# A change to a kernel

A Trainium2 kernel in raw Bass. Each change is traced through the code before it is run; then its result is given, and at the end why.

## The inputs

From the reference program:

~~~python
D_MODEL = 1024
BATCH = 1
SEQ = 1024
DEPTH = 1
CHUNK = 64
N_MEM = 256
EPS = 1e-6
GLA_HEADS = 4
GLA_DK = 64
GLA_DV = 128
GLA_WIDTH = GLA_HEADS * GLA_DV
GLA_KW = GLA_HEADS * GLA_DK
GATE_RANK = 16
GATE_TAU = 16.0
SG_WIDTH = D_MODEL - GLA_WIDTH
SG_GROUPS = 4
SG_GROUP_CH = SG_WIDTH // SG_GROUPS
SG_BLOCK = 128
X_HEADS = 4
X_HEAD_DIM = D_MODEL // X_HEADS
D_FF = -(-8 * D_MODEL // (3 * 256)) * 256
OFF_Q = 0
OFF_K = OFF_Q + GLA_KW
OFF_V = OFF_K + GLA_KW
OFF_G = OFF_V + GLA_WIDTH
OFF_A = OFF_G + GLA_WIDTH
OFF_U = OFF_A + GATE_RANK
OFF_SV = OFF_U + SG_WIDTH
D_IN = OFF_SV + SG_WIDTH
kernel_name = "hybrid_gla_gmlp_memxattn_sandwich"
_drawn_inputs = setup_inputs
def setup_inputs(seed: int = 0) -> dict:
    key = jax.random.key(seed)
    ks = jax.random.split(key, 24)
    L = DEPTH
    def w(k, shape, fan_in):
        return jax.random.normal(k, shape, jnp.float32) * (fan_in ** -0.5)
    def gain(k, shape):
        return 1.0 + 0.02 * jax.random.normal(k, shape, jnp.float32)
    def small(k, shape):
        return 0.02 * jax.random.normal(k, shape, jnp.float32)
    return {
        "x": jax.random.normal(ks[0], (BATCH, SEQ, D_MODEL), jnp.float32),
        "mem": jax.random.normal(ks[1], (BATCH, N_MEM, D_MODEL), jnp.float32),
        "norm_mix_pre": gain(ks[2], (L, D_MODEL)),
        "w_in": w(ks[3], (L, D_MODEL, D_IN), D_MODEL),
        "w_gate_up": w(ks[4], (L, GATE_RANK, GLA_KW), GATE_RANK),
        "b_gate": 0.5 + 0.1 * jax.random.normal(ks[5], (L, GLA_KW), jnp.float32),
        "gla_onorm": gain(ks[6], (L, GLA_WIDTH)),
        "sg_ln_g": gain(ks[7], (L, SG_WIDTH)),
        "sg_ln_b": small(ks[8], (L, SG_WIDTH)),
        "w_spatial": 0.5 * w(ks[9], (L, SG_GROUPS, SG_BLOCK, SG_BLOCK), SG_BLOCK),
        "b_spatial": gain(ks[10], (L, SG_GROUPS, SG_BLOCK)),
        "w_out": w(ks[11], (L, GLA_WIDTH + SG_WIDTH, D_MODEL), GLA_WIDTH + SG_WIDTH),
        "norm_mix_post": gain(ks[12], (L, D_MODEL)),
        "norm_x_pre": gain(ks[13], (L, D_MODEL)),
        "norm_mem": gain(ks[14], (L, D_MODEL)),
        "w_xq": w(ks[15], (L, D_MODEL, D_MODEL), D_MODEL),
        "w_xkv": w(ks[16], (L, D_MODEL, 2 * D_MODEL), D_MODEL),
        "w_xo": w(ks[17], (L, D_MODEL, D_MODEL), D_MODEL),
        "norm_x_post": gain(ks[18], (L, D_MODEL)),
        "norm_ffn_pre": gain(ks[19], (L, D_MODEL)),
        "w_ffn_gu": w(ks[20], (L, D_MODEL, 2 * D_FF), D_MODEL),
        "w_ffn_down": w(ks[21], (L, D_FF, D_MODEL), D_FF),
        "norm_ffn_post": gain(ks[22], (L, D_MODEL)),
    }
def setup_inputs(seed=0):
    import zlib
    import numpy as np
    out = dict(_drawn_inputs(seed))
    spreads = {}
    factors = {'gla_onorm': 5.458,
     'sg_ln_g': 8.0,
     'sg_ln_b': 8.0,
     'b_spatial': 5.197,
     'norm_mix_post': 3.613,
     'norm_x_pre': 4.205,
     'norm_mem': 2.992,
     'norm_x_post': 13.821,
     'norm_ffn_pre': 11.247,
     'norm_ffn_post': 22.961}
    for name, (base, spread) in spreads.items():
        noise = np.random.default_rng([zlib.crc32(name.encode()), seed]).standard_normal(out[name].shape)
        drawn = base * np.exp(spread * noise) if base else spread * noise
        out[name] = __import__('jax').numpy.asarray(drawn.astype(out[name].dtype))
    for name, factor in factors.items():
        out[name] = (out[name] * factor).astype(out[name].dtype)
    return out
~~~

## The kernel

This version passes the check below. Parts that the changes do not touch are left out, as marked.

~~~python
from contextlib import ExitStack
import concourse.bass as bass
from concourse import mybir
F32 = mybir.dt.float32
F32R = mybir.dt.float32r
ACT = mybir.ActivationFunctionType
ALU = mybir.AluOpType
AX = mybir.AxisListType
P = 128
EPS = 1e-6
CHUNK = 64
HEADS = 4
# ... lines 13 to 18 left out
def build(nc, x, x_t, mem, mem_t, gains, w_in, w_a, w_gate_up, b_gate, sg_ln_g, sg_ln_b,
# ... lines 20 to 23 left out
    KT, TT, MT = D // P, T // P, NM // P
    CW = 512
    GW = HEADS * DV
    KW = HEADS * DK
    DFF = w_ffn_down.shape[1]
    FT = DFF // P
    FP = FT // 2
    XD = D // HEADS
    assert T == 1024 and D == 1024 and NM == 256 and XD == 256 and FT == 22
    w_xqT = w_xq[0]
    w_gu, w_down = w_ffn_gu, w_ffn_down[0]
# ... lines 35 to 37 left out
    h_dram = {name: nc.dram_tensor("hidden_" + name, [FP, P, CW], F32, kind="Internal").ap()
              for name in ("a11", "a12", "a21", "a22", "s1", "s2", "s3", "s4")}
    wd_dram = nc.dram_tensor("down_sums", [FP, P, 4, CW], F32, kind="Internal").ap()
# ... lines 41 to 48 left out
    def raw_no(p):
        return p % NRAW_DEEP if p < DEEP else (p - DEEP) % NRAW
    def raw_uses(p):
        return sum(raw_no(q) == raw_no(p) for q in range(p))
    def raw_before(p):
        return max((q for q in range(p) if raw_no(q) == raw_no(p)), default=None)
    def splits(p):
        return p + 1
    NSPLIT = splits(NPIECE - 1)
    SEQ = [("p1", 0), ("p2", 0), ("p1", 1), ("p2", 1)]
    SEQ += [("p5", 0), ("p5", 1), ("p6", 0), ("p6", 1)]
    SEQ += [("p3", 0), ("p7", 0), ("p3", 1), ("p4", 0), ("p7", 1)]
    for i in range(2, FT - 1):
        SEQ += [("p1", i), ("p5", i), ("p2", i), ("p6", i), ("p4", i - 1), ("p3", i), ("p7", i)]
# ... lines 63 to 68 stand in the diff
    A_OF = {"p1": "a11", "p2": "a12", "p6": "s2", "p5": "s1", "p7": "s3", "p3": "s4", "p4": "a22"}
    B_OF = {"p5": 0, "p7": 1, "p4": 2, "p6": 3}
    PAIRS = len(DOWN) * FP
    def pair_in_ring(m):
        return m < PAIRS - FP
    ORDER = []
    for m in range(PAIRS - FP):
        ORDER.append(m)
        if m >= 8 and m % 5 == 0 and PAIRS - FP + m // 5 - 2 < PAIRS:
            ORDER.append(PAIRS - FP + m // 5 - 2)
    assert sorted(ORDER) == list(range(PAIRS))
    POS = {m: n for n, m in enumerate(ORDER)}
    STEPS = []
    for name, b in CHUNKS:
# ... lines 83 to 99 left out
    def free_count(n, who):
        return sum(freed_by(s) == who for s in STEPS[:n + 1])
    TR_AT = {n: [] for n in range(len(STEPS) + LAG)}
    for t in range(TT):
        TR_AT[SNO["u", 0, t] + LAG].append(("mix", t))
        TR_AT[SNO["wo", 1, t] + LAG].append(("xn2", t))
        TR_AT[SNO["s", 1, t] + LAG].append(("probs", t))
        TR_AT[SNO["o", 1, t] + LAG].append(("xn3", t))
# ... lines 108 to 113 left out
    TR_PAIR = [0 if kind == "mix" else (i + 1) % 2 if kind == "xn3" else (n + 1) % 2 for n, (kind, i) in enumerate(TRS)]
    SPLIT_AT = {n: [] for n in range(len(STEPS))}
    for c, (name, b) in enumerate(CHUNKS):
# ... lines 117 to 125 left out
        for j, s in enumerate(at):
            SPLIT_AT[SNO[s]].append(4 * c + j)
# ... lines 128 to 134 left out
    def squares(job):
        return sum(j[0] != "ln" for j in JOBS[:JNO[job] + 1])
# ... lines 137 to 139 left out
    def stage_uses(no, m):
        return sum(stage_no(q) == no for q in range(m))
    XHS = [(n, t) for n in ("xn2", "xn3") for t in range(TT)]
    XHNO = {g: n for n, g in enumerate(XHS)}
    ctx = ExitStack()
    with ctx:
        base = (nc.sbuf_base + 63) // 64 * 64
        K = 1024
        at = {}
        pos = base
        for name, size in (("act_hi", 32 * K), ("act_lo", 32 * K), ("w_hi", 32 * K), ("w_lo", 32 * K),
                           ("raw", 12 * K), ("resid", 32 * K), ("half", 16 * K), ("tok", 8 * K),
# ... lines 152 to 180 left out
        half = place("half", [P, TT, CW], F32, at["half"])
        memT_hi = place("memT_hi", [P, KT, NM], F32R, at["half"])
        memT_lo = place("memT_lo", [P, KT, NM], F32R, at["half"] + 8 * K)
        raw_a = place("raw_a", [P, KT, RANK], F32, at["half"])
# ... lines 185 to 192 left out
        stage_b = place("stage_b", [P, 3, CW], F32, at["half"] + 8 * K)
# ... lines 194 to 201 left out
        NVEC = sum(w for _, w in VECTORS)
# ... lines 203 to 217 left out
        top = little("top", [P, 2, 2])
        den = little("den", [P, 2, 2])
        wraw = [[place("wraw0", [P, 2, CW], F32, at["raw"]), place("wraw1", [P, 2, CW], F32, at["raw"] + 4 * K)],
                [place("wraw2", [P, 2, CW], F32, at["resid"] + 16 * K), place("wraw3", [P, 2, CW], F32, at["tok"])]]
        gain_pre = place("gain_pre", [P, D], F32, at["raw"] + 8 * K)
        t2 = [place(f"t2_{i}", [P, CW], F32, at["gain"] + 2 * i * K) for i in range(2)]
        sums12_hi = place("sums12_hi", [P, 4, KT, P], F32R, at["half"])
        sums34_hi = place("sums34_hi", [P, KT, CW], F32R, at["w_hi"])
        sums34_lo = place("sums34_lo", [P, KT, CW], F32R, at["w_lo"])
        p1b = [spare[:, :], wsT[:, :, :].rearrange("p a b -> p (a b)")]
        ffn = place("ffn", [P, 16, CW], F32, at["resid"])
        u2b, p5b = [ffn[:, i, :] for i in (10, 11)], [ffn[:, i, :] for i in (12, 13, 14)]
        g1b = [ffn[:, i, :] for i in (15, 0)]
# ... lines 231 to 236 stand in the diff
                   place("last_hi1", [P, 3, 2, CW], F32R, at["w_hi"])]
        last_lo = [place("last_lo0", [P, 8, 2, CW], F32R, at["act_lo"]),
                   place("last_lo1", [P, 3, 2, CW], F32R, at["w_lo"])]
        c1x = place("c1x", [P, 2, 4, CW], F32, at["half"])
        c11, c12 = ([c1x[:, i, 2 * h:2 * h + 2, :] for h in range(2)] for i in range(2))
        c22 = [place("c22a", [P, 2, CW], F32, at["w_hi"] + 12 * K)[:, :, :],
               place("c22b", [P, 2, CW], F32, at["w_lo"] + 12 * K)[:, :, :]]
# ... lines 244 to 251 stand in the diff
                return act_hi[:, k, lo], act_lo[:, k, lo]
            if kind == "p2":
                return act_hi[:, 4 + k, lo], act_lo[:, 4 + k, lo]
            if kind == "p4":
                return act_hi[:, 4 + k, up], act_lo[:, 4 + k, up]
            if kind == "p5":
                return sums12_hi[:, :, k, :], act_hi[:, k, up].rearrange("p (a n) -> p a n", a=4)
            if kind == "p6":
                return sums12_hi[:, :, 4 + k, :], act_lo[:, k, up].rearrange("p (a n) -> p a n", a=4)
            o = 0 if kind == "p7" else 4
            return sums34_hi[:, o + k, :], sums34_lo[:, o + k, :]
        def b_of(kind, i):
            if kind == "p6":
                return t2[i % 2][:, :]
            return gate_up(i, {"p1": 2, "p2": 3, "p3": 1, "p5": 2, "p7": 0, "p4": 3}[kind])
        def pair_at(m, hi):
            if pair_in_ring(m):
                s = (NPROD + 2 * m) % RING
                return (w_hi if hi else w_lo)[:, 1, s:s + 2, :]
            k = m - (PAIRS - FP)
            return (last_hi if hi else last_lo)[k // 8][:, k % 8, :, :]
        ps = ctx.enter_context(nc.psum_tensor("ps", [P, 8, CW], F32))
        Z, TR, U, O = 3, 4, 6, 7
        SUF = TR
        def kv_psum(rows, c, pr):
            return ps[rows, (U, TR + 1)[c], pr * P:(pr + 1) * P]
        def o_psum(rows, h):
            return ps[rows, (O, TR)[h % 2], (h // 2) * DV:(h // 2 + 1) * DV]
        def a_psum(t):
            return ps[:, (TR + 1, U)[t % 2], 0:P]
        def z_psum(t):
            return ps[:, (Z, O)[t % 2], 0:KW]
# ... lines 284 to 290 stand in the diff
            return 6 + i % 2
        XX, YY = (4, 5, 2, 3), (0, 1, 6, 7)
# ... lines 293 to 299 stand in the diff
        x_back = [sem(f"x_back{i}") for i in range(TT)]
        stored, out_stored = [sem(f"stored{i}") for i in range(9)], sem("out_stored")
        consts = sem("consts")
        columns_landed, mem_landed = sem("columns_landed"), [sem(f"mem_landed{i}") for i in range(2)]
        mem_hi, mem_lo = sem("mem_hi"), sem("mem_lo")
        mem_cols_ready, mem_rows_turned, mem_rows_ready = (sem("mem_cols_ready"), sem("mem_rows_turned"),
                                                           sem("mem_rows_ready"))
        k_scaled, k_hi, k_lo = sem("k_scaled"), sem("k_hi"), sem("k_lo")
        xt_landed, xt_hi, xt_lo = [sem(f"xt_landed{k}") for k in range(KT)], sem("xt_hi"), sem("xt_lo")
        ws_landed, ws_ready = sem("ws_landed"), sem("ws_ready")
        hi_split, lo_split = sem("hi_split"), sem("lo_split")
        squared, rstd_ready, xh_ready = sem("squared"), sem("rstd_ready"), sem("xh_ready")
        tr_done, tr_hi, tr_lo = sem("tr_done"), sem("tr_hi"), sem("tr_lo")
        mm_done, free_act, free_dve = sem("mm_done"), sem("free_act"), sem("free_dve")
# ... lines 314 to 317 left out
        suf_done, suf_read, kdec_ready = sem("suf_done"), sem("suf_read"), sem("kdec_ready")
# ... lines 319 to 327 left out
        s1_ready, s2_ready, s34_ready = sem("s1_ready"), sem("s2_ready"), sem("s34_ready")
        ring_hi, ring_lo, prod = sem("ring_hi"), sem("ring_lo"), sem("prod")
# ... lines 330 to 334 left out
        wd_landed, wd_summed, wd_stored = sem("wd_landed"), sem("wd_summed"), sem("wd_stored")
        pair_landed = [sem(f"pair_landed{i}") for i in range(4)]
        c_part, c21_done = {c: sem("part_" + c) for c in ("p1", "p2", "p6", "p5", "p7", "p3")}, sem("c21_done")
# ... lines 338 to 351 left out
        def bank(n, w=CW):
            return ps[:, n % MM_BANKS, 0:w]
        def tr_source(g):
# ... lines 355 to 357 left out
            elif kind == "probs":
                return [half[:, i, h * P:(h + 1) * P] for h in range(4)] + \
# ... lines 360 to 409 left out
        def _(sp):
# ... lines 411 to 432 left out
            for p in range(2, NPIECE):
# ... lines 434 to 443 left out
                        sp.wait_ge(stored[no], 16 * stage_uses(no, 32))
                    sp.dma_start(gain[:, 0:GW], sg_ln_g[0:1, :].broadcast_to([P, GW])).then_inc(gains_landed, 16)
                    sp.dma_start(gain[:, GW:D], sg_ln_b[0:1, :].broadcast_to([P, GW])).then_inc(gains_landed, 16)
                if p == 4 * CNO[("wo", 0)] + 3:
                    sp.wait_ge(ln_ready, TT)
                    sp.dma_start(gain[:, :], norm_mix_post[0:1, :].broadcast_to([P, D])).then_inc(gains_landed, 16)
                c, j = divmod(p, 4)
                if c in (CNO[("wo", 1)], CNO[("s", 0)]):
                    for t in ((2 * j - 2, 2 * j - 1) if c == CNO[("wo", 1)] else (2 * j + 6, 2 * j + 7)):
                        if 0 <= t < TT:
                            sp.wait_ge(tr_done, TRNO["mix", t] + 1)
                            sp.dma_start(resid[:, t, :], xd[t]).then_inc(x_back[t], 16)
                if p == 4 * CNO[("o", 0)] + 3:
# ... lines 457 to 464 stand in the diff
            gu_load(0, 1)
            gu_load(0, 0)
            for t in range(TT):
                if t == TT - 1:
                    sp.wait_ge(s2_ready, 1)
                    gu_load(1, 0)
                    sp.wait_ge(tr_done, TRNO["xn3", TT - 2] + 1)
                    gu_load(1, 1)
# ... lines 473 to 495 stand in the diff
                if n < 2:
                    sp.wait_ge(ring_lo, PNO["p4", FT - 2] + 1)
                elif n < 4:
                    sp.wait_ge(ring_lo, PNO["p4", FT - 1] + 1)
                else:
                    sp.wait_ge(ring_lo, NPROD + 2 * (n - 4) + 2)
                a = A_OF[kind]
                if a == "a11":
                    sp.wait_ge(u2_stored[k % 2], 16 * (k // 2 + 1))
                elif a == "a12":
                    sp.wait_ge(u2_stored[(k + FP) % 2], 16 * ((k + FP) // 2 + 1))
                elif a == "a22":
                    sp.wait_ge(p5_stored[(k + FP) % 3], 16 * ((k + FP) // 3 + 1))
# ... lines 509 to 513 left out
                if kind in B_OF:
                    sp.wait_ge(wd_stored, 32 * (k + 1))
                    b = wd_dram[k][:, B_OF[kind], :]
                else:
                    b = wdk[int(kind == "p2" or kind == "p3"), k][:, int(kind == "p3"), :]
                sp.dma_start(pairs[n % 4][:, 1, :], b).then_inc(pair_landed[n % 4], 16)
            for n, m in enumerate(ORDER):
                pair_load(n)
                if m >= PAIRS - FP:
                    continue
                if m == 2 * FP:
                    sp.wait_ge(prod, NPROD + FP)
                    sp.wait_ge(h1_done, FT)
                    sp.wait_ge(pool_sums, 3 * FP)
                    for s, n in ((u2_stored[0], FP), (u2_stored[1], FP), (p5_stored[0], 8), (p5_stored[1], 7),
                                 (p5_stored[2], 7), (r_stored, 2 * FP), (s_stored, 2 * FP), (wd_stored, 2 * FP)):
                        sp.wait_ge(s, 16 * n)
                if 2 * FP < m <= 2 * FP + TT:
                    t = m - 2 * FP - 1
# ... lines 533 to 541 left out
        def _(pool):
# ... lines 543 to 619 left out
            for i in range(FT):
                u2, p5 = u2b[i % 2], p5b[i % 3]
                if i < FP:
# ... lines 623 to 627 left out
                k = i - FP
# ... lines 629 to 655 left out
        def _(act):
# ... lines 657 to 686 left out
            def tr_evac(g):
                n = TRNO[g]
                act.wait_ge(tr_done, n + 1)
                if g[0] == "xn3":
# ... lines 691 to 719 left out
            def evac(n):
# ... lines 721 to 753 left out
                elif kind == "v":
# ... lines 755 to 757 left out
                    nc.scalar.activation(decay[:, t, :], ps[:, SUF, KW:KW + 4], ACT.Exp,
                                         scale=1.0 / GATE_TAU).then_inc(suf_read, 1)
# ... lines 760 to 764 left out
                    nc.scalar.activation(half[:, t, :], bank(n), ACT.Copy,
# ... lines 766 to 775 left out
                elif kind == "sv":
# ... lines 777 to 779 left out
                    nc.scalar.activation(half[:, t, :], bank(n), ACT.Gelu_apprx_tanh,
# ... lines 781 to 794 left out
                elif kind == "s":
                    act.wait_ge(top_ready, 8 * b + t + 1)
                    dst = half[:, t, :] if b == 0 else tok[:, t % 2, 0:CW]
# ... lines 798 to 800 left out
                        ins = nc.scalar.activation(dst[:, h * NM:(h + 1) * NM], bank(n)[:, h * NM:(h + 1) * NM],
                                                   ACT.Exp, bias=top[:, t % 2, h:h + 1], scale=XD ** -0.5,
                                                   accum_out=den[:, t % 2, h:h + 1])
                        if h:
                            ins.then_inc(free_act, 1)
                        else:
                            ins.then_inc(exp_ready, 1)
            def new_tile(kind, t):
                act.wait_ge(resid_ready, t + 1 + (TT if kind == "o" else 0))
                square((kind + "_x", t), [resid[:, t, 0:CW], resid[:, t, CW:D]])
            def ring_in(n):
                kind, i = SEQ[n]
                if n >= RING:
                    act.wait_ge(prod, n - RING + 1)
# ... lines 815 to 821 stand in the diff
            def pair_in(n):
                m = ORDER[n]
                act.wait_ge(pair_landed[n % 4], 32 * (n // 4 + 1))
                if not pair_in_ring(m):
                    act.wait_ge(prod, NPROD)
                elif m < 4:
                    act.wait_ge(prod, NPROD + 2 * m + 2 - RING)
                else:
                    act.wait_ge(prod, NPROD + m - 3)
                nc.scalar.activation(pair_at(m, True), pairs[n % 4], ACT.Copy).then_inc(ring_hi, 2)
            def sum1_in(t):
                act.wait_ge(s1_sum, t - 3)
                act.wait_ge(resid_ready, TT + (4 if t < 7 else 8))
                nc.scalar.activation(sums12_hi[:, t - 4, 0:4, :], resid[:, t, 0:CW].rearrange("p (a n) -> p a n", a=4),
# ... lines 836 to 846 left out
            def gu_evac(n):
                kind, i = SEQ[n]
                act.wait_ge(prod, n + 1)
                if kind == "p1":
                    if i >= 2:
                        act.wait_ge(h0_done, i - 1)
                    nc.scalar.activation(p1b[i % 2], ps[:, x_bank(i), :], ACT.Copy).then_inc(p1_done, 1)
                elif kind == "p5":
                    if i < 3:
                        act.wait_ge(s2_ready, 4)
                    else:
                        act.wait_ge(p5_stored[i % 3], 16 * (i // 3))
                    if i - 3 >= FP:
                        act.wait_ge(pool_sums, 3 * (i - 3 - FP) + 2)
                    nc.scalar.activation(p5b[i % 3], ps[:, y_bank(i), :], ACT.Copy).then_inc(p5_done, 1)
                elif kind == "p6":
                    if i >= 2:
                        act.wait_ge(u2_stored[i % 2], 16 * (i // 2))
                    if i - 2 >= FP:
                        act.wait_ge(pool_sums, 3 * (i - 2 - FP) + 3)
                    nc.scalar.activation(u2b[i % 2], ps[:, x_bank(i), :], ACT.Copy).then_inc(u2_done, 1)
                    act.wait_ge(g0_done, i + 1)
                    nc.scalar.activation(p1b[i % 2], p1b[i % 2], ACT.Silu).then_inc(silu0_done, 1)
                elif kind == "p4":
                    if i >= 2:
                        act.wait_ge(h1_done, i - 1)
                    nc.scalar.activation(g1b[i % 2], ps[:, x_bank(i), :], ACT.Silu).then_inc(silu1_done, 1)
            def dn_copy(kind):
                act.wait_ge(prod, NPROD + FP * (DOWN.index(kind) + 1))
# ... lines 876 to 902 left out
            for n in range(len(STEPS)):
# ... lines 904 to 931 left out
                for kind, t in TR_AT[n]:
                    if kind == "xn3" and t >= 4:
                        sum1_in(t)
                        sum2_in(t)
            tr_evac(("xn3", 6))
# ... lines 937 to 939 left out
            sum1_in(6)
            sum2_in(6)
            new_tile("o", 7)
            ring_in(4)
            for t in (4, 5, 6):
                sum34_in(t)
            tr_evac(("xn3", 7))
            sum1_in(7)
            ring_in(5)
            gu_evac(0)
            sum2_in(7)
            ring_in(6)
            gu_evac(2)
# ... lines 953 to 959 stand in the diff
                elif (n + RING - NPROD) % 2:
                    pair_in((n + RING - NPROD) // 2)
            for m in range(PAIRS):
                kind = DOWN[m // FP]
                if m % FP == FP - 1 and kind in ("p1", "p6", "p5"):
                    dn_copy(kind)
                if m + 4 in POS and pair_in_ring(m + 4):
                    n = POS[m + 4]
                    pair_in(n)
                    if n + 1 < PAIRS and not pair_in_ring(ORDER[n + 1]):
                        pair_in(n + 1)
            for t in range(TT):
                h, j = divmod(t, 4)
                if h == 0:
                    act.wait_ge(c_part["p2"], 2)
                    act.wait_ge(c_part["p3"], 2)
                    square(("ffn_y", t), [c11[j // 2][:, j % 2, :], c12[j // 2][:, j % 2, :]], p1b[0])
                if t == 3:
                    act.wait_ge(c_part["p7"], 2)
# ... lines 979 to 986 left out
        def _(dve):
# ... lines 988 to 992 left out
            def xh(g):
                kind, t = g
                job = {"xn2": ("wo_x", t), "xn3": ("o_x", t)}[kind]
# ... lines 996 to 1000 left out
                elif kind == "xn3":
                    dve.wait_ge(tr_done, TRNO["probs", TT - 2 + t] + 1)
                if kind == "xn3":
# ... lines 1004 to 1008 left out
            def tr_evac(g):
                n = TRNO[g]
                if g[0] == "xn3":
# ... lines 1012 to 1052 left out
            def residual(kind, t):
# ... lines 1054 to 1058 left out
                for h, src in enumerate((half_of(t) if kind == "o" else half[:, t, :], spare[:, :])):
# ... lines 1060 to 1080 left out
            def evac(n):
# ... lines 1082 to 1099 left out
                elif kind == "v":
                    dve.wait_ge(suf_read, t + 1)
# ... lines 1102 to 1120 left out
                elif kind == "sv":
                    dve.wait_ge(free_act, free_count(n, "act"))
                    hv = half[:, t, :]
# ... lines 1124 to 1144 left out
                elif kind in ("wo", "o"):
# ... lines 1146 to 1151 left out
                    dst = half[:, t, :]
# ... lines 1153 to 1162 left out
                elif kind == "s":
# ... lines 1164 to 1170 left out
                    def probs():
                        dve.wait_ge(free_act, free_count(n, "act"))
                        link(nc.vector.reciprocal(den[:, t % 2, :], den[:, t % 2, :]))
                        dst = half[:, t, :] if b == 0 else tok[:, t % 2, 0:CW]
# ... lines 1175 to 1184 left out
            def scan(t):
                dve.wait_ge(u_done, t + 1)
                if t == 0:
                    dve.wait_ge(consts, 7)
                if t >= 2:
                    dve.wait_ge(o_done, t - 1)
                if t:
                    dve.wait_ge(state_ready, t)
                for c in range(2):
                    for pr in range(2):
                        prev = state[:, (t + 1) % 2, 1, pr, :] if c == 0 else state[:, t % 2, 0, pr, :]
                        ins = nc.vector.scalar_tensor_tensor(
                            out=state[:, t % 2, c, pr, :], in0=prev, scalar=decay[:, t, 2 * pr + c:2 * pr + c + 1],
                            in1=kv_psum(slice(0, P), c, pr), op0=ALU.mult, op1=ALU.add)
                        if (c, pr) != (1, 1):
                            link(ins)
                ins.then_inc(state_ready, 1)
            def ring_out(n):
                kind, i = SEQ[n]
                dve.wait_ge(ring_hi, n + 1)
                nc.vector.tensor_tensor(w_lo[:, 1, n % RING, :], b_of(kind, i),
                                        w_hi[:, 1, n % RING, :].bitcast(F32), ALU.subtract).then_inc(ring_lo, 1)
            def pair_out(n):
                m = ORDER[n]
                dve.wait_ge(ring_hi, NPROD + 2 * n + 2)
                nc.vector.tensor_tensor(pair_at(m, False), pairs[n % 4], pair_at(m, True).bitcast(F32),
                                        ALU.subtract).then_inc(ring_lo, 2)
            def sum1_out(t):
                up = slice(t * P, (t + 1) * P)
                dve.wait_ge(s1_hi, t - 3)
                nc.vector.tensor_tensor(act_hi[:, 0:4, up], resid[:, t, 0:CW].rearrange("p (a n) -> p a n", a=4),
                                        sums12_hi[:, t - 4, 0:4, :].bitcast(F32), ALU.subtract).then_inc(s1_ready, 1)
            def sum2_out(t):
                up = slice(t * P, (t + 1) * P)
                dve.wait_ge(s2_hi, t - 3)
                nc.vector.tensor_tensor(act_lo[:, 0:4, up], resid[:, t, CW:D].rearrange("p (a n) -> p a n", a=4),
                                        sums12_hi[:, t - 4, 4:8, :].bitcast(F32), ALU.subtract).then_inc(s2_ready, 1)
            def sum34_out(t):
                j = t - 4
                cols = slice(j * P, (j + 1) * P)
                dve.wait_ge(s34_hi, j + 1)
                nc.vector.tensor_tensor(sums34_lo[:, :, cols], resid[:, j, :].rearrange("p (a n) -> p a n", a=8),
# ... lines 1227 to 1233 stand in the diff
                nc.vector.tensor_tensor(gate_up(i, 0), gate_up(i, 1), gate_up(i, 0),
                                        ALU.subtract).then_inc(t_done[i % 2], 1)
            def gu_sum2(i):
                dve.wait_ge(t_done[i % 2], 4 * (i // 2) + 1)
                nc.vector.tensor_tensor(t2[i % 2][:, :], gate_up(i, 1), gate_up(i, 2), ALU.subtract).then_inc(t_done[i % 2], 1)
            def gu_sum4(i):
                dve.wait_ge(t_done[i % 2], 4 * (i // 2) + 3)
                nc.vector.tensor_tensor(gate_up(i, 3), gate_up(i, 3), t2[i % 2][:, :], ALU.subtract).then_inc(t_done[i % 2], 1)
            def gu_add(n):
                kind, i = SEQ[n]
                if kind == "p2":
                    dve.wait_ge(prod, n + 1)
                    dve.wait_ge(p1_done, i + 1)
                    nc.vector.tensor_tensor(p1b[i % 2], ps[:, z_bank(i), :], p1b[i % 2], ALU.add).then_inc(g0_done, 1)
                elif kind == "p3":
# ... lines 1249 to 1255 left out
                elif kind == "p7":
# ... lines 1257 to 1259 left out
                elif kind == "p4":
# ... lines 1261 to 1263 left out
            def wd_sum(k, s):
                if s == 0:
                    dve.wait_ge(wd_landed, 32 * (k + 1))
                    nc.vector.tensor_tensor(wd[0], wd[1], wd[0], ALU.subtract).then_inc(wd_summed, 1)
                    nc.vector.tensor_tensor(wd[1], wd[3], wd[1], ALU.subtract).then_inc(wd_summed, 1)
                    return
                dve.wait_ge(wd_summed, 4 * k + 2)
                nc.vector.tensor_tensor(wd[3], wd[3], wd[0], ALU.subtract).then_inc(wd_summed, 1)
                dve.wait_ge(wd_summed, 4 * k + 3)
                nc.vector.tensor_tensor(wd[2], wd[2], wd[3], ALU.subtract).then_inc(wd_summed, 1)
            def dn_add(kind):
                dve.wait_ge(prod, NPROD + FP * (DOWN.index(kind) + 1))
                before, banks, c = {"p2": ("p1", YY, c11), "p7": ("p5", XX, c22), "p3": ("p6", YY, c12)}[kind]
# ... lines 1277 to 1292 left out
                fs = slice(4 * b, 4 * b + 4)
                nc.vector.tensor_tensor(kv_lo[:, fs, :], k_raw[:, fs, :], kv_hi[:, fs, :].bitcast(F32),
                                        ALU.subtract).then_inc(k_lo, 1)
            def xt_split(k):
                dve.wait_ge(xt_hi, XT_NO[k] + 1)
                nc.vector.tensor_tensor(act_lo[:, k, :], xT_raw[:, k, :], act_hi[:, k, :].bitcast(F32),
                                        ALU.subtract).then_inc(xt_lo, 1)
            dve.wait_ge(columns_landed, 16)
            for h in range(2):
                dve.wait_ge(mem_hi, h + 1)
                fs = slice(4 * h, 4 * h + 4)
                nc.vector.tensor_tensor(memT_lo[:, fs, :], memT_raw[:, fs, :], memT_hi[:, fs, :].bitcast(F32),
                                        ALU.subtract).then_inc(mem_lo, 1)
                split(h)
# ... lines 1307 to 1312 stand in the diff
                new = n > 0 and STEPS[n - 1][:2] in (("wo", 1), ("o", 1))
                then = evac(n - 1) if kv or new else None
                if new:
                    then()
                    then = None
                for g in TR_AT[n]:
                    tr_evac(g)
                if n > 0 and not kv and not new:
                    then = evac(n - 1)
                for p in SPLIT_AT[n]:
                    split(p)
                if n == len(STEPS) - 1:
                    ring_out(0)
# ... lines 1326 to 1333 stand in the diff
                    dve.wait_ge(consts, 1)
                    dve.wait_ge(rstd_ready, JNO["mem", 1] + 1)
                    for t in range(MT):
                        nc.vector.tensor_scalar(mem_cols[:, t, :], ident[:, :], 0.0, mem_rstd[:, t:t + 1],
                                                ALU.mult, ALU.add).then_inc(mem_cols_ready, 1)
                if n == 5:
                    dve.wait_ge(mem_rows_turned, 1)
                    nc.vector.tensor_copy(mem_rows, ps[:, TR, 0:NM]).then_inc(mem_rows_ready, 1)
                    keys_scaled(0)
                if n == 6:
                    keys_out(0)
                if n == 9:
                    keys_scaled(1)
                if n == 10:
# ... lines 1348 to 1366 left out
                for kind, t in TR_AT[n]:
                    if kind == "xn3" and t >= 4:
                        sum1_out(t)
                        sum2_out(t)
            tr_evac(("xn3", 6))
# ... lines 1372 to 1375 left out
            xh(("xn3", 7))
            gu_sum2(0)
            ring_out(4)
            sum34_out(4)
            tr_evac(("xn3", 7))
            sum2_out(7)
            ring_out(6)
            gu_sum3(1)
            gu_sum2(1)
            ring_out(7)
            for t in (5, 6, 7):
                sum34_out(t)
            ring_out(8)
            gu_sum4(0)
# ... lines 1390 to 1397 stand in the diff
                        ring_out(e)
                    if SEQ[e][0] == "p1":
                        gu_sum1(SEQ[e][1])
                        gu_sum3(SEQ[e][1])
                        gu_sum2(SEQ[e][1])
                    elif SEQ[e][0] == "p2":
                        gu_sum4(SEQ[e][1])
                elif (e - NPROD) % 2:
                    pair_out((e - NPROD) // 2)
            def final(t):
                h, j = divmod(t, 4)
                one = ps[:, XX[j], :] if h else c11[j // 2][:, j % 2, :]
                two = (c22 if h else c12)[j // 2][:, j % 2, :]
# ... lines 1411 to 1425 left out
            for m in range(PAIRS):
                kind = DOWN[m // FP]
                if m % FP == FP - 1 and kind in ("p2", "p7", "p3"):
# ... lines 1429 to 1443 left out
        def _(pe):
# ... lines 1445 to 1449 left out
            def transposes(g):
                kind, i = g
                n = TRNO[g]
                before = [m for m in range(n) if TR_PAIR[m] == TR_PAIR[n]]
                if before:
                    pe.wait_ge(tr_lo, 2 * before[-1] + 2)
                if kind == "xn2" and TR_PAIR[n]:
                    pe.wait_ge(mix_ready, TT)
                if kind in ("xn2", "xn3"):
                    pe.wait_ge(xh_ready, XHNO[kind, i] + 1)
                elif kind == "mix":
                    pe.wait_ge(mix_ready, i + 1)
                    pe.wait_ge(gla_ready, i + 1)
                elif kind == "probs":
                    pe.wait_ge(probs_ready, TT + i + 1)
                for j, s in enumerate(tr_source(g)):
                    bank_ = TR + 2 * TR_PAIR[n] + j // 4
                    ins = nc.tensor.transpose(ps[:, bank_, (j % 4) * P:(j % 4 + 1) * P], s, ident[:, :])
                ins.then_inc(tr_done, 1)
            def linear(n, t, w=CW, off=0):
                c = chunk_of(STEPS[n])
                s = c % 2
                for k in range(KT):
# ... lines 1473 to 1477 left out
                    if n == len(STEPS) - 1 and k == 3:
                        transposes(("xn3", 6))
# ... lines 1480 to 1493 left out
            for n, (kind, b, t) in enumerate(STEPS):
# ... lines 1495 to 1498 left out
                if kind == "v":
                    pe.wait_ge(loga_ready, t + 1)
                    if t:
                        pe.wait_ge(suf_read, t)
                    lg = resid[:, t, 0:KW]
                    nc.tensor.matmul(ps[:, SUF, 0:KW], later[:, :], lg, start=True, stop=True)
                    for pr in range(2):
                        ins = nc.tensor.matmul(ps[:, SUF, KW + 2 * pr:KW + 2 * pr + 2],
                                               resid[:, t, pr * P:(pr + 1) * P], inchunk[:, :], start=True, stop=True)
                    ins.then_inc(suf_done, 1)
                if kind == "g" or (kind, t) == ("sv", 0):
                    if kind == "sv" or t:
                        o = t - 1 if kind == "g" else TT - 1
                        pe.wait_ge(state_ready, o + 1)
                        if o:
                            pe.wait_ge(gla_ready, o)
                        for cc in range(2):
                            for h in range(HEADS):
                                hp = slice(DK * (h % 2), DK * (h % 2) + DK)
                                cs = CW + KW + P * (h // 2) + CHUNK * cc
                                ins = nc.tensor.matmul(o_psum(slice(CHUNK * cc, CHUNK * (cc + 1)), h),
                                                       resid[hp, o, cs:cs + CHUNK],
                                                       state[hp, o % 2, cc, h // 2, :], start=True, stop=True)
                        ins.then_inc(o_done, 1)
                if kind == "g":
                    pe.wait_ge(kdec_ready, t + 1)
                    pe.wait_ge(free_act, free_count(SNO["v", 0, t], "act"))
                    if t:
                        pe.wait_ge(state_ready, t)
                    for cc in range(2):
                        cp = slice(CHUNK * cc, CHUNK * (cc + 1))
                        for h in range(HEADS):
                            hp = slice(DK * (h % 2), DK * (h % 2) + DK)
                            ins = nc.tensor.matmul(kv_psum(hp, cc, h // 2),
                                                   resid[cp, t, CW + h * DK:CW + (h + 1) * DK],
                                                   half[cp, t, h * DV:(h + 1) * DV], start=True, stop=True)
# ... lines 1535 to 1540 left out
                if kind == "u":
# ... lines 1542 to 1548 left out
                    for h in range(HEADS):
                        ins = nc.tensor.matmul(sg_psum(t, h), wsT[:, h, :],
                                               half[:, t, h * P:(h + 1) * P], start=True, stop=True)
# ... lines 1552 to 1615 left out
            def product(n):
                kind, i = SEQ[n]
                pe.wait_ge(ring_lo, n + 1)
                x, y, z = x_bank(i), y_bank(i), z_bank(i)
                if kind == "p1":
                    if i == 0:
                        pe.wait_ge(tr_lo, 2 * (TRNO["xn3", 3] + 1))
# ... lines 1623 to 1627 left out
                elif kind == "p5":
                    if i == 0:
                        pe.wait_ge(s1_ready, 4)
                        pe.wait_ge(tr_lo, 2 * (TRNO["xn3", 6] + 1))
# ... lines 1632 to 1645 left out
                elif kind == "p3":
                    if i == 0:
                        pe.wait_ge(s34_ready, 4)
                    pe.wait_ge(p5_done, i + 1)
                elif kind == "p7":
                    pe.wait_ge(u2_done, i + 1)
                else:
                    pe.wait_ge(up1_done, i + 1)
                b = {"p2": z, "p5": y, "p3": y}.get(kind, x)
                s = n % RING
                dst = ps[:, b, :]
                if kind in ("p5", "p6"):
                    dst = dst.rearrange("p (a n) -> p a n", a=4)
                for k in range(4):
                    fs = slice(k * P, (k + 1) * P)
# ... lines 1661 to 1670 stand in the diff
                kind = DOWN[q]
                hi, lo = pair_at(m, True), pair_at(m, False)
                ts = slice(j * P, (j + 1) * P)
                return three(ps[:, (XX, YY)[q % 2][j], :], (hi[:, 0, ts], lo[:, 0, ts]), (hi[:, 1, :], lo[:, 1, :]),
                             k == 0 and kind in ("p1", "p2", "p5"), last, kind in ("p6", "p7", "p4", "p3"))
            for m in range(PAIRS - FP):
                q, k = divmod(m, FP)
                kind = DOWN[q]
                pe.wait_ge(ring_lo, NPROD + 2 * POS[m] + 2)
                if k == 0:
                    if kind == "p1":
                        pe.wait_ge(g0_done, FT)
                    elif kind == "p2":
                        pe.wait_ge(silu1_done, FT)
                        pe.wait_ge(up0_done, FT)
                    else:
                        pe.wait_ge(c_part[{"p6": "p1", "p5": "p2", "p7": "p6", "p3": "p5"}[kind]], 2)
                for j in range(4):
                    ins = down(m, j, k == FP - 1)
                ins.then_inc(prod, 1)
            pe.wait_ge(c_part["p7"], 2)
            for js in ((0, 1), (2,), (3,)):
                for m in range(PAIRS - FP, PAIRS):
                    pe.wait_ge(ring_lo, NPROD + 2 * POS[m] + 2)
# ... lines 1695 to 1701 left out
def kernel(**inputs):
# ... lines 1703 to 1719 left out
    for name in _INS:
# ... lines 1721 to 1728 left out
        args.append(nc.dram_tensor(f"in_{name}", a.shape, _mybir.dt.from_np(a.dtype), kind="ExternalInput").ap())
    shape = inputs["x"].shape
    args.append(nc.dram_tensor("out_y", shape, _mybir.dt.float32, kind="ExternalOutput").ap())
# ... lines 1732 to 1734 left out
~~~

## The check

Each version is built for the chip and then run in the instruction-level simulator with its race detector on. The run must end, and the outputs must be finite and agree with the reference within bounds. A version can fail by a data race, a semaphore race, a deadlock, NaN or inf, wrong values, a read of memory that it has not written, or a refusal by the build. The simulator fills memory that was never written with NaN and refuses most reads of bytes that still belong to an earlier tile.

## Change 1, to the kernel above

~~~diff
--- before.py
+++ after.py
@@ -63,6 +63,7 @@
     i = FT - 1
     SEQ += [("p1", i), ("p5", i), ("p2", i), ("p6", i), ("p3", i), ("p7", i), ("p4", i - 1), ("p4", i)]
     PNO = {p: n for n, p in enumerate(SEQ)}
+    WD_LAG = 2
     NPROD = len(SEQ)
     T_OF = {"p5": 1, "p7": 2, "p6": 3, "p4": 4}
     DOWN = ["p1", "p2", "p6", "p5", "p7", "p3", "p4"]
@@ -231,6 +232,7 @@
         s2b, s4b, r11, r21 = (ffn[:, i, :] for i in (1, 2, 3, 6))
         wdh = [place("wd0", [P, 2, CW], F32, at["tok"] + 4 * K), ffn[:, 4:6, :]]
         wd = [wdh[i // 2][:, i % 2, :] for i in range(4)]
+        wraw.append([wdh[1], wdh[0]])
         pair3 = place("pair3", [P, 2, CW], F32, at["tok"] + 4 * K)
         pairs = [v[:, :, :] for v in (wraw[0][0], wraw[0][1], wraw[1][1], pair3)]
         last_hi = [place("last_hi0", [P, 8, 2, CW], F32R, at["act_hi"]),
@@ -244,8 +246,12 @@
         gain_post = place("gain_post", [P, D], F32, at["raw"] + 8 * K)
         def half_of(t):
             return half[:, t if t < 4 else 6 + t % 2, :]
+        def gu_set(i):
+            return 2 if i == 2 else i % 2
+        def gu_uses(i):
+            return sum(gu_set(j) == gu_set(i) for j in range(i + 1))
         def gate_up(i, q):
-            return wraw[i % 2][q // 2][:, q % 2, :]
+            return wraw[gu_set(i)][q // 2][:, q % 2, :]
         def a_of(kind, k):
             lo, up = slice(0, CW), slice(CW, T)
             if kind == "p1":
@@ -284,7 +290,7 @@
         def sg_psum(t, h):
             return ps[:, (U, O)[t % 2], h * P:(h + 1) * P]
         def x_bank(i):
-            return (i + 1) % 2
+            return i % 2
         def z_bank(i):
             return 2 + i % 2
         def y_bank(i):
@@ -293,7 +299,7 @@
         def sem(name):
             return ctx.enter_context(nc.semaphore(name))
         raw_landed = [sem(f"raw_landed{i}") for i in range(NRAW_DEEP)]
-        gu_landed = [[sem(f"gu_landed{i}{h}") for h in range(2)] for i in range(2)]
+        gu_landed = [[sem(f"gu_landed{i}{h}") for h in range(2)] for i in range(3)]
         small_landed, part_landed = sem("small_landed"), sem("part_landed")
         gains_landed = sem("gains_landed")
         tok_landed = [sem(f"tok_landed{i}") for i in range(2)]
@@ -457,8 +463,8 @@
                     sp.wait_ge(resid_ready, TT)
                     sp.dma_start(gain[:, :], norm_x_post[0:1, :].broadcast_to([P, D])).then_inc(gains_landed, 16)
             def gu_load(i, half):
-                sp.dma_start(wraw[i % 2][half][:, :, :],
-                             w_gu[i, half].rearrange("p (a n) -> p a n", a=2)).then_inc(gu_landed[i % 2][half], 16)
+                sp.dma_start(wraw[gu_set(i)][half][:, :, :],
+                             w_gu[i, half].rearrange("p (a n) -> p a n", a=2)).then_inc(gu_landed[gu_set(i)][half], 16)
             sp.wait_ge(lo_split, splits(NPIECE - 2))
             sp.dma_start(gain_pre[:, :], norm_ffn_pre[0:1, :].broadcast_to([P, D])).then_inc(pre_landed, 16)
             sp.wait_ge(lo_split, splits(NPIECE - 1))
@@ -473,23 +479,25 @@
                 sp.wait_ge(resid_ready, TT + t + 1)
                 sp.dma_start(x_dram[t], resid[:, t, :]).then_inc(x_back[t], 16)
             sp.wait_ge(tr_done, TRNO["xn3", TT - 1] + 1)
+            gu_load(2, 1)
+            sp.wait_ge(s34_ready, 3)
+            gu_load(2, 0)
             sp.dma_start(gain_post[:, :], norm_ffn_post[0:1, :].broadcast_to([P, D])).then_inc(post_landed, 16)
             wdk = w_down.rearrange("(h k p) (g n) -> h k p g n", h=2, p=P, g=2)
-            for i in range(FT):
-                if i + 2 < FT:
-                    sp.wait_ge(ring_lo, PNO["p4", i] + 1)
-                    gu_load(i + 2, 1)
-                    gu_load(i + 2, 0)
-                if i == 0:
-                    sp.wait_ge(s34_ready, 4)
-                elif i <= FP:
-                    sp.wait_ge(wd_summed, 4 * i)
+            for i in range(1, FT):
+                sp.wait_ge(ring_lo, PNO["p4", i] + 1)
+                for j in (3, 4) if i == 1 else (i + 2,) if 2 < i < FT - 2 else ():
+                    gu_load(j, 1)
+                    gu_load(j, 0)
+                k = i - WD_LAG
+                if 0 < k <= FP:
+                    sp.wait_ge(wd_summed, 4 * k)
                     for h in range(2):
-                        sp.dma_start(wd_dram[i - 1][:, 2 * h:2 * h + 2, :], wdh[h][:, :, :]).then_inc(wd_stored, 16)
-                    sp.wait_ge(wd_stored, 32 * i)
-                if i < FP:
+                        sp.dma_start(wd_dram[k - 1][:, 2 * h:2 * h + 2, :], wdh[h][:, :, :]).then_inc(wd_stored, 16)
+                    sp.wait_ge(wd_stored, 32 * k)
+                if 0 <= k < FP:
                     for h in range(2):
-                        sp.dma_start(wdh[h][:, :, :], wdk[h, i]).then_inc(wd_landed, 16)
+                        sp.dma_start(wdh[h][:, :, :], wdk[h, k]).then_inc(wd_landed, 16)
             def pair_load(n):
                 m = ORDER[n]
                 kind, k = DOWN[m // FP], m % FP
@@ -815,7 +823,7 @@
                 else:
                     act.wait_ge(mm_done, LAST[CNO[("o", 0)]] + 1)
                 if kind in ("p1", "p2", "p3"):
-                    act.wait_ge(gu_landed[i % 2][int(kind != "p3")], 16 * (i // 2 + 1))
+                    act.wait_ge(gu_landed[gu_set(i)][int(kind != "p3")], 16 * gu_uses(i))
                 else:
                     act.wait_ge(t_done[i % 2], 4 * (i // 2) + T_OF[kind])
                 nc.scalar.activation(w_hi[:, 1, n % RING, :], b_of(kind, i), ACT.Copy).then_inc(ring_hi, 1)
@@ -953,7 +961,12 @@
             ring_in(7)
             sum34_in(7)
             for n in range(NPROD):
-                if n not in (0, 2):
+                if n == 3:
+                    gu_evac(4)
+                    gu_evac(5)
+                elif n == 5:
+                    gu_evac(6)
+                elif n not in (0, 2, 4, 6):
                     gu_evac(n)
                 if n + RING < NPROD:
                     ring_in(n + RING)
@@ -1227,7 +1240,7 @@
                                         sums34_hi[:, :, cols].bitcast(F32), ALU.subtract).then_inc(s34_ready, 1)
             def gu_sum1(i):
                 for h in range(2):
-                    dve.wait_ge(gu_landed[i % 2][h], 16 * (i // 2 + 1))
+                    dve.wait_ge(gu_landed[gu_set(i)][h], 16 * gu_uses(i))
                 nc.vector.tensor_tensor(gate_up(i, 2), gate_up(i, 0), gate_up(i, 2),
                                         ALU.subtract).then_inc(t_done[i % 2], 1)
             def gu_sum3(i):
@@ -1307,6 +1320,8 @@
             split(2)
             split(3)
             for n in range(len(STEPS)):
+                if STEPS[n][0] == "g":
+                    scan(STEPS[n][2])
                 if n >= 2 and STEPS[n - 2][:2] in (("wo", 1), ("o", 1)):
                     xh(("xn2" if STEPS[n - 2][0] == "wo" else "xn3", STEPS[n - 2][2]))
                 kv = n > 0 and STEPS[n - 1][0] in ("xk", "xv")
@@ -1326,8 +1341,6 @@
                     ring_out(1)
                     gu_sum1(0)
                     gu_sum3(0)
-                if STEPS[n][:2] == ("g", 0):
-                    scan(STEPS[n][2])
                 if n in XT_AT:
                     xt_split(XT_AT[n])
                 if n == 2:
@@ -1390,8 +1403,9 @@
             gu_sum4(1)
             for n in range(NPROD):
                 gu_add(n)
-                if SEQ[n][0] in ("p4", "p7") and SEQ[n][1] - int(SEQ[n][0] == "p7") in range(FP):
-                    wd_sum(SEQ[n][1] - int(SEQ[n][0] == "p7"), int(SEQ[n][0] == "p7"))
+                k = SEQ[n][1] - int(SEQ[n][0] == "p7") - WD_LAG
+                if SEQ[n][0] in ("p4", "p7") and k in range(FP):
+                    wd_sum(k, int(SEQ[n][0] == "p7"))
                 e = n + RING
                 if e < NPROD:
                     if e > 8:
@@ -1661,10 +1675,10 @@
                     ins = three(dst, (w_hi[:, 1, s, fs], w_lo[:, 1, s, fs]), a_of(kind, k),
                                 k == 0 and kind in ("p1", "p2", "p5"), k == 3,
                                 kind in ("p6", "p7", "p4", "p3"))
+                    if n == 3 and k == 0:
+                        transposes(("xn3", 7))
                 ins.then_inc(prod, 1)
             for n in range(NPROD):
-                if n == 3:
-                    transposes(("xn3", 7))
                 product(n)
             def down(m, j, last):
                 q, k = divmod(m, FP)
~~~

### Trace

1. The hunks in order.
 - `WD_LAG = 2` is a new constant.
 - `wraw` gains a third set `[wdh[1], wdh[0]]`: half 0 is `ffn[:, 4:6, :]`, half 1 is `wd0` at tok+4K.
 - `gu_set`/`gu_uses` replace `i % 2` and `i // 2 + 1`.
 - `x_bank` swaps PSUM banks 0 and 1.
 - `gu_landed` grows to three pairs of semaphores.
 - `gu_load` uses `gu_set`.
 - SP loads tile 2 early, loads tiles 3 and 4 together, and moves the down-weight traffic two trips later.
 - ACT `ring_in` takes the new counts, and the ACT loop moves `gu_evac(4)`, `(5)` and `(6)` forward.
 - DVE `gu_sum1` takes the new counts, `scan` moves to the loop head, and `wd_sum` lags by 2.
 - PE `transposes(("xn3", 7))` moves inside product 3, after k = 0.

2. Counts. `gu_set` gives 0,1,2,1,0,1 for i = 0..5. `gu_uses` gives 1,1,1,2,2,3; the last tile, i = 21, is the 11th use of set 1, target 176. Set 0 holds 0,4,6,...,20, ten uses, last target 160. Loads: 0, 1, 2 come before the loop; i = 1 issues 3 and 4; `2 < i < FT - 2` gives i = 3..19 and loads 5..21. Each tile is loaded once, in rising order per set, and each half has its own semaphore, so the counts agree. `t_done[i % 2]` keeps four increments per tile in the same parity order.

3. Can a set be overwritten while in use? SEQ indices: p4 0 is 11, p4 1 is 17, p1 3 is 20, p4 2 is 24. Tiles 3 and 4 wait for `ring_lo` ≥ 18, so p4 0 and p4 1, the last reads of sets 0 and 1, are past both ACT and DVE. Tile 5 waits for p4 3 (index 31, count 32), and p1 5 is index 34. Tile 21 waits for p4 19. The `SEQ` tail keeps p4 20 and p4 21 last, and `pair_load` still waits for them before reusing `wraw[0]` and `wraw[1]`. This closes.

4. Is the memory of set 2 free at the early load? Half 1 is tok slot 1. `gu_load(2, 1)` follows `sp.wait_ge(tr_done, TRNO["xn3", TT - 1] + 1)`; the existing `gu_load(1, 1)` takes tok slot 0 after xn3 6, which fits two alternating token slots. Half 0 is bytes 8K..12K of resid, row j = 2. `sum34_out(6)` is the third increment of `s34_ready`; it reads `resid[:, 2, :]` after ACT's `s34_hi`. A count of 3 therefore covers row 2, and row 3 is not touched. The lines of DVE's in-place sums are left out; the DVE read printed here comes after them.

5. Does the wd load collide with set 2? At i = 2, `k = 0`, SP has waited for `ring_lo` ≥ 25, which covers p4 2, the last reader of tile 2. SEQ puts p3 2 and p7 2 at 18 and 19, before 24. DVE `wd_sum(0, 0)` runs at n = 24 and waits for `wd_landed` 32; `wd_sum(0, 1)` runs at p7 3, n = 26. SP at i = 3 waits for `wd_summed` 4, stores, waits for `wd_stored` 32, then loads k = 1. The last store is k = 11 at i = 13, inside range(1, 22). The memory is ordered.

6. Could SP's waiting now starve the ring? `w_hi` is 32 KiB, and with two halves of 2 KiB columns the ring holds 8 slots. SP at i = 3 loads tile 5 before it waits for `wd_summed` 4. DVE supplies that at n = 26, before `ring_out(34)`, and needs nothing beyond tile 4 until then. `ring_lo` ≥ 32 is met by DVE at n = 23. Later trips repeat this seven indices on. There is no cycle.

7. ACT order. Before the loop it evacuates 0 and 2. At n = 3 it waits for `prod` 5 and 6 before `ring_in(11)`; products 4 and 5 use slots 4 and 5, filled before the loop. At n = 5 `gu_evac(6)` needs `prod` 7 and `g0_done` 1; DVE gives the latter at n = 1. Tile 2's `ring_in(13)` follows. The dropped `gu_evac(3)` held only a wait on `prod`, since p2 has no evacuation branch. The `s2_ready` 4 guard still precedes the first writes of `p5b` and `u2b`.

8. Does the moved transpose break product 3? Product 3 is p2 1 in bank 3. `TR_PAIR` for xn3 7 is (7+1)%2 = 0, banks 4 and 5. The Trainium skill's PSUM page limits a first-matmul clear to its own bank, so the group open in bank 3 keeps its bits. Product 3 reads the `lo` columns of `act_hi`, not those tile 7 fills. ACT waits for `tr_done` before `gu_evac(0)`, yet products 0 to 2 are not blocked by that wait: their first uses of the banks precede any evacuation in these buffers. `ring_out(4)` precedes DVE's `tr_evac(("xn3", 7))`, and the `ring_lo` count runs in SEQ order, so the slot of product 3 is ready earlier.

9. Does `scan` at the loop head wait for something DVE does later? At g, t it needs `u_done` t+1; PE needs `kdec_ready` t+1, `state_ready` t and, for the outputs, `gla_ready` t-1. The step list is left out, but `for name, b in CHUNKS` and the sv 0 branch with `TT - 1` indicate chunk order. Then before g 0 comes v 7, and v 0 was evacuated long before. For a middle t = 4, scan 3 and the evacuation of g 2 belong to the previous iteration; for t = 7, likewise 6 and 5. `o_done` t-1 comes from PE's step g, t-1. An interleaved v/g order would deadlock; the storage of v per tile in `half[:, t, :]` speaks against it.

10. Is bank 0 free when p1 0 first writes it? Projections use `n % MM_BANKS`, and Z = 3 fits three banks. PE's wait for `xh_ready` of xn3 6 inside the last step shows that the outputs of o 5 and o 6 were consumed; only o 7's two banks, one for each half, may still be read by DVE. `ring_out(0)` comes too early to order the read of o 7's second half. Whether that half sits in bank 0 depends on the step total, and the waits in product's p1 and p2 branches are also left out, so no collision follows from what is printed. Later, x-bank names in PE, ACT and DVE all go through `x_bank`, and evacuations follow it.

11. Weighing: no certain fault is found. The riskiest new access is the load of tile 2's half 0 over resid row 2, closed by `sp.wait_ge(s34_ready, 3)`. The remaining risk is the swapped first bank against the last projection's reader, then the step order behind `scan`. The forecast is that the kernel passes.

Verdict before the run: it passes the check (chance of passing: 64 in 100).

### Result

The version failed with a data race.

~~~text
PsumBankConflict: PSUM bank conflict (core 0): PE WRITE(ps) and the earlier Activation READ(ps) both use PSUM bank 4, partitions 0-31, and nothing orders them: the earlier instruction is Activation instruction #218 and engine PE is only synchronized with Activation instructions through #215.
Prior Instruction I-2112 : ACT Activation out=[dt.float32@decay_81_set+28:[[32, 128], [1, 4]]] in=[dt.float32@ps_set+2304:[[4096, 128], [1, 4]], 0, 0.0625, 0] func=ActivationFunctionType.Exp  update:S[suf_read]++1
Current Instruction I-7636 :  PE Matmult out=[dt.float32@ps_set+2048:[[4096, 64], [1, 128]]] in=[dt.float32@state_66_set+65536:[[1024, 64], [1, 128]], dt.float32@resid_57_set+525056:[[8192, 64], [1, 64]]] start_tensor_calc=True stop_tensor_calc=True tile_size=(64, 64) tile_position=(64, 0) 
~~~

## Trying a fix

PE's write is `o_psum` for h = 1, bank `TR` = 4. Its resid offset 525056 is 64 * 8192 + 768, so o = 0, cc = 0: the outputs of tile 0 at step g 1. Activation #218 is the `decay` Exp out of `ps[:, SUF, KW:KW + 4]`, also bank 4. PE's v 7 waits for `suf_read` 7, reaching #215; #218 is therefore likely tile 7's read. At g 1, PE waits for `state_ready` 1 alone, as o is 0. Formerly `scan(0)` followed `evac(n - 1)` of v 7, whose `suf_read` 8 wait reached PE through `state_ready`. The hunk putting `scan` at the loop head breaks that chain. PE needs `suf_read` TT before its first output write. Waiting there keeps the early scan; later output writes follow in PE's order.

~~~diff
--- before.py
+++ after.py
@@ -1527,4 +1527,6 @@
                         if o:
                             pe.wait_ge(gla_ready, o)
+                        else:
+                            pe.wait_ge(suf_read, TT)
                         for cc in range(2):
                             for h in range(HEADS):
~~~

`suf_read` rises once per v tile, so TT is its final count, and the wait orders tile 7's read before every output write in banks 4 and 7. The v steps precede the g steps on PE and ACT, so the count should arrive without help from g 1. No semaphore or memory is added. What remains is a fault hidden behind this one: the swapped bank of `x_bank(0)` against the last projection's reader, or another order that the later scan carried. Chance of passing: 77 in 100.

The patched version passed the check.

The run confirms that the missing order was the fault: with `else: pe.wait_ge(suf_read, TT)` it passes. It shows no second fault behind it; the patched version was not run on a chip. The patch cures the fault and keeps the early `scan`. The cause's "likely tile 7's read" is certain: `decay` at +28, four columns a tile, is tile 7. That the v steps precede the g steps rests on left-out lines.

## Why change 1 failed

The rule is the Trainium skill's, on its PSUM page: a PE write and an ACT read of one bank and quadrant at the same time collide even at disjoint columns. That page says that such an overlap raises `PSUM_COLLISION` and that the read can return wrong data; this version was not run on a chip. Before the change, DVE's own order protected these lines: its wait in the v branch stood ahead of the first `state_ready` increment.

The trace in hindsight. Step 9 went wrong. It looked at the moved `scan` and asked only whether it would "wait for something DVE does later". It did not list what the old place had implied. Its count of `gla_ready` t-1 for the outputs is right, but at t = 1 that count is 0, and the step did not follow this up.

The printed lines showed the danger. `SUF = TR` and `o_psum` share bank 4. The old `scan` call followed `then = evac(n - 1)`, and the DVE v branch waits on `suf_read`. In PE's `g` step the output matmuls come before `pe.wait_ge(kdec_ready, t + 1)`, so that wait for tile 1 cannot help them, and step `g` 0 asks only for `kdec_ready` 1. The step's reading that all v steps come before g 0 holds with what the message shows.

Step 10's stated PSUM worry concerned bank 0, not the bank in the message. Step 11 named the load of tile 2's half 0 as the riskiest new access and forecast a pass. The forecast was wrong, and the patched version passes with that load as it stands. The SEQ indices in steps 3, 5 and 6 recount correctly.

To carry over. When a block that increments a semaphore is moved ahead of a wait on the same engine, check each waiter of that semaphore for an order it had only through that wait, and compare PSUM use by bank and quadrant, not by column.
